# A change to a kernel

A Trainium2 kernel in Tile. Each change is traced through the code before it is run; then its result is given, and at the end why.

## The inputs

From the reference program:

~~~python
D_MODEL = 1024
BATCH = 1
SEQ = 256
DEPTH = 2
CHUNK = 64
D_POOL = D_MODEL // 4
POOL_WINDOWS = (2, 4, 8, 16)
N_POOL_GROUPS = len(POOL_WINDOWS)
POOL_GROUP = D_POOL // N_POOL_GROUPS
D_GMLP = 3 * D_MODEL // 8
GMLP_HEADS = 4
GMLP_HEAD_DIM = D_GMLP // GMLP_HEADS
GMLP_BLOCK = 128
D_CONV = D_MODEL - D_POOL - D_GMLP
CONV_WIDTH = 31
D_MIX = D_POOL + D_GMLP + D_CONV
D_IN = D_POOL + 2 * D_GMLP + 2 * D_CONV
D_FF = 2816
N_EXPERTS = 8
TOP_K = 2
D_FF_EXPERT = 3584
N_DENSE = (DEPTH + 1) // 2
N_MOE = DEPTH // 2
EPS = 1e-6
HEAD_DIM = 64
SWA_Q_HEADS = 8
SWA_KV_HEADS = 2
SWA_G = SWA_Q_HEADS // SWA_KV_HEADS
DSA_Q_HEADS = 8
DSA_KV_HEADS = 1
DSA_G = DSA_Q_HEADS // DSA_KV_HEADS
IDX_HEADS = 8
IDX_DIM = 32
TOPK_MAX = 256
WINDOW = 128
BLOCK = 128
ROPE_THETA = 10000.0
PLE_DIM = 256
MIX_WIDTH = (SWA_Q_HEADS + DSA_Q_HEADS) * HEAD_DIM
D_FF_2 = -(-(8 * D_MODEL) // (3 * 256)) * 256
DN_ALPHA = (2 * DEPTH) ** 0.25
DN_BETA = (8 * DEPTH) ** -0.25
LN_EPS = 1e-5
def setup_inputs(seed=0):
    out = dict(first_inputs(seed))
    for name, value in second_inputs(seed + 1).items():
        if name != "x":
            out[name + "_2"] = value
    return out
def setup_inputs(seed=0):
    import zlib
    import numpy as np
    out = dict(_drawn_inputs(seed))
    spreads = {}
    factors = {'attn_sinks_2': 8.0, 'idx_k_g_2': 8.0, 'idx_k_b_2': 8.0}
    for name, (base, spread) in spreads.items():
        noise = np.random.default_rng([zlib.crc32(name.encode()), seed]).standard_normal(out[name].shape)
        drawn = base * np.exp(spread * noise) if base else spread * noise
        out[name] = __import__('jax').numpy.asarray(drawn.astype(out[name].dtype))
    for name, factor in factors.items():
        out[name] = (out[name] * factor).astype(out[name].dtype)
    return out
~~~

## The kernel

This version passes the check below. Parts that the changes do not touch are left out, as marked.

~~~python
import numpy as np
from contextlib import ExitStack
import concourse.bass as bass
import concourse.tile as tile
from concourse import mybir
F32 = mybir.dt.float32
F32R = mybir.dt.float32r
BF16 = mybir.dt.bfloat16
I32 = mybir.dt.int32
AF = mybir.ActivationFunctionType
ALU = mybir.AluOpType
AX = mybir.AxisListType
T = 256
D = 1024
KD = 8
CH = 2048
NP = 12
FF = 2816
NFF = FF // 256
EXPERTS = 8
FE = 3584
NE = FE // 512
DEPTH = 2
WIN_OUT = (424, 512, 256, 512)
HEADS_A = (0, 4, 1, 5, 2, 6, 3, 7)
RMS_EPS = 1e-6
LN_EPS = 1e-5
ALPHA = float((2 * DEPTH) ** 0.25)
NEG = -1e30
# ... lines 30 to 32 left out
MAGIC = 12582912.0
def _ws(w, groups):
    k, n = w.shape
    t = w.reshape(k // 128, 128, n // 128, 128)
    return np.stack([
        np.concatenate([t[:, :, g, :].transpose(1, 0, 2) for g in grp], axis=2).reshape(128, -1)
        for grp in groups
    ])
def _ts(w, kt):
    k, n = w.shape
    return np.ascontiguousarray(
        w.reshape(k // (128 * kt), kt, 128, n).transpose(0, 2, 1, 3).reshape(-1, 128, kt * n))
def _cols(v):
    return v.reshape(-1, 128).T
def prep(i):
# ... lines 48 to 68 left out
    m["fd"] = _ts(a["ffn_wd"][0], 2)
    moe = np.empty((EXPERTS, NE, 6, 128, CH), np.float32)
    for s, nm in ((0, "moe_wg"), (2, "moe_wu")):
        w = a[nm][0].reshape(EXPERTS, 2, 4, 128, NE, 512)
        moe[:, :, s:s + 2] = w.transpose(0, 4, 1, 3, 2, 5).reshape(EXPERTS, NE, 2, 128, CH)
    w = a["moe_wd"][0].reshape(EXPERTS, NE, 2, 2, 128, D)
    moe[:, :, 4:6] = w.transpose(0, 1, 2, 4, 3, 5).reshape(EXPERTS, NE, 2, 128, CH)
    m["moe"] = moe.reshape(EXPERTS * NE * 6, 128, CH)
    m["router"] = np.ascontiguousarray(a["moe_router"][0].reshape(8, 128, 8).transpose(1, 0, 2).reshape(128, 64))
    cuts = np.cumsum([512, 128, 128, 512, 64, 64, 256, 32])
    for l in range(DEPTH):
# ... lines 80 to 90 left out
        m[f"gd{l}"] = _ts(a["w_down_2"][l], 2)
        pg = a["w_pg_2"][l]
        m[f"pg{l}"] = np.concatenate([_ts(pg[:, :512], 4), _ts(pg[:, 512:], 4)])
        m[f"pp{l}"] = _ts(a["w_pp_2"][l], 2)
        m[f"pT{l}"] = np.ascontiguousarray(a["p_2"][l, 0].reshape(256, 2, 128).transpose(2, 1, 0).reshape(128, 512))
    m["rows"] = np.concatenate(
        [a["norm1_g"][0], a["norm2_g"][0], a["norm1_g"][1], a["norm2_g"][1], a["final_g"],
         a["ln_in_g_2"], a["ln_in_b_2"]]
        + [a[n][l] for l in range(DEPTH) for n in ("ln1_g_2", "ln1_b_2", "ln2_g_2", "ln2_b_2")]
    ).reshape(15, D)
    m["small"] = np.concatenate(
        [a[n][l] for l in range(DEPTH) for n in ("gm_norm_g",)]
        + [a["attn_sinks_2"][l] for l in range(DEPTH)]
        + [a[n][l] for l in range(DEPTH) for n in ("idx_k_g_2", "idx_k_b_2")]).reshape(1, -1)
    m["pos"] = np.ascontiguousarray(a["positions_2"].reshape(2, 128).T)
    f = np.float32
    ident = np.eye(128, dtype=f)
# ... lines 108 to 121 left out
C_ID, C_CAUS, C_PREV, C_WIN, C_INV, C_IOTA, C_TRI = 0, 128, 256, 512, 544, 576, 832
ROW = {n: i for i, n in enumerate(
    ["n10", "n20", "n11", "n21", "final", "lnig", "lnib"]
    + [f"{n}{l}" for l in range(DEPTH) for n in ("ln1g", "ln1b", "ln2g", "ln2b")])}
class Net:
    def __init__(self, tc, I, out, ctx, stop=None):
        self.tc, self.nc, self.I, self.out, self.stop = tc, tc.nc, I, out, stop
        nc = self.nc
        P = lambda n, b, **k: ctx.enter_context(tc.tile_pool(name=n, bufs=b, **k))
        self.raws = P("raws", 4)
        self.whs = P("whs", 4)
        self.wls = P("wls", 4)
        self.cp = P("cp", 1)
        self.bcp = P("bcp", 2)
        self.st = P("st", 4)
        self.xs = P("xs", 2)
        self.act = P("act", 1)
        self.acc = P("acc", 4, space=bass.MemoryType.PSUM)
        self.wps = P("wps", 4, space=bass.MemoryType.PSUM)
        self.alt = 0
        cpt = lambda shape, dt, n: self.cp.tile(shape, dt, tag=n, name=n)
        self.x = cpt([128, 2, D], F32, "x")
        self.const = cpt([128, 960], F32, "const")
        self.ident = cpt([128, 128], F32, "ident")
        self.mhalf = cpt([128, 2], F32, "mhalf")
        self.small = cpt([128, 912], F32, "small")
        self.identr = cpt([128, 128], F32R, "identr")
        self.identb = cpt([128, 128], BF16, "identb")
        self.maskb = cpt([128, 256], BF16, "maskb")
        self.tri = cpt([128, 256], BF16, "tri")
        nc.vector.memset(self.mhalf, -0.5)
        self.after = ()
        for h in range(2):
            nc.sync.dma_start(self.x[:, 0, h * 512:h * 512 + 512], I["x"][0][:, h * 512:h * 512 + 512])
        self.first_row = self.row("n10")
        nc.sync.dma_start(self.ident, I["const"][:, C_ID:C_ID + 128])
        nc.sync.dma_start(self.x[:, 1], I["x"][1])
    def load_small(self):
        nc = self.nc
        nc.scalar.dma_start(self.const, self.I["const"])
        nc.vector.tensor_copy(self.identr, self.ident)
        nc.scalar.dma_start(self.small, self.I["small"].to_broadcast([128, 912]))
        nc.vector.tensor_copy(self.tri[:, :128], self.const[:, C_TRI:C_TRI + 128])
        nc.vector.memset(self.tri[:, 128:], 1.0)
        nc.vector.tensor_copy(self.identb, self.ident)
        nc.vector.tensor_copy(self.maskb, self.const[:, C_PREV:C_PREV + 256])
    def load(self, src):
        F = src.shape[-1]
        raw = self.raws.tile([128, CH], F32, tag="raw", name="raw")
        self.nc.sync.dma_start(raw[:, :F], src)
        return raw[:, :F]
    def split(self, raw):
        nc = self.nc
        F = raw.shape[-1]
        h = self.whs.tile([128, CH], F32R, tag="wh", name="wh")
        lo = self.wls.tile([128, CH], F32R, tag="wl", name="wl")
        with ExitStack() as e:
            for i in self.after:
                e.enter_context(self.tc.issue_after(i.ins))
            nc.scalar.activation(h[:, :F], raw, AF.Copy)
            nc.vector.tensor_tensor(lo[:, :F], raw, h[:, :F].bitcast(F32), op=ALU.subtract)
        return h[:, :F], lo[:, :F]
    def wchunk(self, src, cols):
        h, lo = self.split(self.load(src))
        v = lambda t: t.rearrange("p (k c) -> p k c", c=cols)
        return v(h), v(lo)
    def mm3(self, ps, a, b, start, stop):
        mm = self.nc.tensor.matmul
        mm(ps, a[0], b[0], start=start, stop=False)
        mm(ps, a[0], b[1], start=False, stop=False)
        mm(ps, a[1], b[0], start=False, stop=stop)
    def ws(self, ps, w, c0, xt, k0=0, first=True, last=True):
        n = w[0].shape[1]
        for k in range(n):
            self.mm3(ps, [t[:, k, c0:c0 + 128] for t in w], [t[:, k0 + k] for t in xt],
                     first and k == 0, last and k == n - 1)
    def tsm(self, ps, w, c0, n, xt, blk, k0, first, last, ks=None):
        kk = range(w[0].shape[1]) if ks is None else ks
        for j, k in enumerate(kk):
            self.mm3(ps, [t[:, k0 + k, blk * 128:blk * 128 + 128] for t in xt],
                     [t[:, k, c0:c0 + n] for t in w],
                     first and j == 0, last and j == len(kk) - 1)
    def pw(self):
        return self.wps.tile([128, 512], F32, tag="w", name="w")
    def pacc(self):
        return self.acc.tile([128, 512], F32, tag="acc", name="acc")
    def row(self, n):
        t = self.bcp.tile([128, D], F32, tag="row", name="row")
        i = ROW[n]
        self.nc.scalar.dma_start(t, self.I["rows"][i:i + 1, :].to_broadcast([128, D]))
        return t
    def hl(self, H, L, ps, scale=None, bias=None):
        nc = self.nc
        if scale is None and bias is None:
            i = nc.scalar.activation(H, ps, AF.Copy)
            j = nc.vector.tensor_tensor(L, ps, H.bitcast(F32), op=ALU.subtract)
        elif scale is not None:
            i = nc.scalar.activation(H, ps, AF.Copy, scale=scale)
            j = nc.vector.scalar_tensor_tensor(L, ps, scale, H.bitcast(F32), op0=ALU.mult, op1=ALU.subtract)
        else:
            i = nc.scalar.activation(H, ps, AF.Identity, bias=bias)
            j = nc.vector.scalar_tensor_tensor(L, ps, bias, H.bitcast(F32), op0=ALU.add, op1=ALU.subtract)
        return i, j
    def to_fm(self, src, xt, blk, kts):
        nc = self.nc
        for g in range(0, len(kts), 4):
            n = min(4, len(kts) - g)
            ps = self.pw()
            for j in range(n):
                nc.tensor.transpose(ps[:, j * 128:(j + 1) * 128], src[:, (g + j) * 128:(g + j + 1) * 128], self.ident)
            sl = (slice(None), slice(kts[g], kts[g] + n), slice(blk * 128, blk * 128 + 128))
            r = self.hl(xt[0][sl], xt[1][sl], ps[:, :n * 128].rearrange("p (k t) -> p k t", t=128))
        return r
    def new_xt(self):
        return (self.act.tile([128, KD, T], F32R, tag="xtH", name="xtH"),
                self.act.tile([128, KD, T], F32R, tag="xtL", name="xtL"))
    def rstd(self, var, eps):
        nc = self.nc
        v = self.st.tile([128, 1], F32, tag="ve", name="ve")
        nc.vector.tensor_scalar(v, var, eps, None, op0=ALU.add)
        r = self.st.tile([128, 1], F32, tag="rs", name="rs")
        nc.gpsimd.tensor_tensor(r, v, self.mhalf[:, :1], op=ALU.pow)
        return r
    def rms(self, src, g, out=None):
        nc = self.nc
        xs = self.xs.tile([128, D], F32, tag="xs", name="xs")
        ss = self.st.tile([128, 2], F32, tag="ss", name="ss")
        for h in range(2):
            s = slice(h * 512, h * 512 + 512)
            nc.scalar.activation(xs[:, s], src[:, s], AF.Square, scale=1.0 / 32.0, accum_out=ss[:, h:h + 1])
        ms = self.st.tile([128, 1], F32, tag="ms", name="ms")
        nc.vector.tensor_tensor(ms, ss[:, 0:1], ss[:, 1:2], op=ALU.add)
        r = self.rstd(ms, RMS_EPS)
        for h in range(2):
            s = slice(h * 512, h * 512 + 512)
            nc.vector.scalar_tensor_tensor((xs if out is None else out)[:, s], src[:, s], r, g[:, s], op0=ALU.mult, op1=ALU.mult)
        return xs
    def stats(self, src, n):
        nc = self.nc
        q = -(-n // 512)
        bs = self.st.tile([128, q, 6], F32, tag="bs", name="bs")
        for j in range(q):
            nc.vector.bn_stats(bs[:, j], src[:, j * 512:min(n, j * 512 + 512)])
        mv = self.st.tile([128, 2], F32, tag="mv", name="mv")
        nc.vector.bn_aggr(mv, bs)
        return mv
    def ln(self, src, g, b, out):
        nc = self.nc
        mv = self.stats(src, D)
        r = self.rstd(mv[:, 1:2], LN_EPS)
        t = self.xs.tile([128, D], F32, tag="xs", name="xs")
        for h in range(2):
            s = slice(h * 512, h * 512 + 512)
            nc.vector.scalar_tensor_tensor(t[:, s], src[:, s], mv[:, 0:1], g[:, s], op0=ALU.subtract, op1=ALU.mult)
            nc.vector.scalar_tensor_tensor(out[:, s], t[:, s], r, b[:, s], op0=ALU.mult, op1=ALU.add)
        return out
    def dump(self, name, ap):
        if self.stop == name:
            self.nc.sync.dma_start(self.out, ap)
            return True
        return False
    def mixers(self, l, xt, norm):
        nc, tc, I = self.nc, self.tc, self.I
        with tc.tile_pool(name=f"mx{l}", bufs=1) as mp, tc.tile_pool(name=f"mx2{l}", bufs=2) as mp2:
            cols = mp.tile([128, 111], F32, tag="cols", name="cols")
            gws = mp.tile([128, 4, 128], F32, tag="gws", name="gws")
            pwt = mp.tile([128, 2, 128], F32, tag="pwt", name="pwt")
            hc = mp.tile([128, 3, 286], F32, tag="hc", name="hc")
            ca = mp.tile([128, 3, 256], F32, tag="ca", name="ca")
            yt = (mp.tile([128, KD, T], F32R, tag="yH", name="yH"), mp.tile([128, KD, T], F32R, tag="yL", name="yL"))
            av = mp.tile([128, 2, 16 + T], F32, tag="av", name="av")
            u = mp.tile([128, 2, 384], F32, tag="u", name="u")
            vn = mp.tile([128, 2, 384], F32, tag="vn", name="vn")
            norm(0)
            nc.scalar.dma_start(cols, I[f"cols{l}"])
            dw = lambda c, k: cols[:, c * 31 + k:c * 31 + k + 1]
            col = lambda base, c: cols[:, base + c:base + c + 1]
            gm_g = self.small[:, 384 * l:384 * l + 384]
            wv = []
            def v_part(b):
                if not b:
                    wv[:] = [self.wchunk(I[f"wv{l}"][c], 384) for c in range(2)]
                ps = self.pw()
                for c in range(2):
                    self.tsm(ps[:, :384], wv[c], 0, 384, xt, b, 4 * c, c == 0, c == 1)
                sq = mp2.tile([128, 384], F32, tag="tmp", name="sq")
                ss = self.st.tile([128, 1], F32, tag="ms", name="ms")
                nc.scalar.activation(sq, ps[:, :384], AF.Square, scale=float(384 ** -0.5), accum_out=ss)
                r = self.rstd(ss, RMS_EPS)
                nc.vector.scalar_tensor_tensor(vn[:, b], ps[:, :384], r, gm_g, op0=ALU.mult, op1=ALU.mult)
# ... lines 312 to 322 left out
            def tap(c, k):
                if k == 30:
                    nc.vector.tensor_scalar(ca[:, c], hc[:, c, 30:286], dw(c, 30), col(93, c), op0=ALU.mult, op1=ALU.add)
                else:
                    nc.vector.scalar_tensor_tensor(ca[:, c], hc[:, c, k:k + 256], dw(c, k), ca[:, c], op0=ALU.mult, op1=ALU.add)
            def fill(n):
                for _ in range(n):
                    cs = [c for c in left if left[c]]
                    if not cs:
                        return
                    c = max(cs, key=lambda c: len(left[c]) - 3 * (c == fill.last))
                    fill.last = c
                    tap(c, left[c].pop(0))
            fill.last = None
            def pe_taps(c):
                ps = pst[c // 2][:, (c % 2) * 256:(c % 2) * 256 + 256]
                for k in range(NP):
                    d = mp2.tile([128, 128], F32, tag="dg", name="dg", bufs=4)
                    nc.scalar.activation(d, self.ident, AF.Copy, scale=dw(c, k))
                    nc.tensor.matmul(ps, d, hc[:, c, k:k + 256], start=k == 0, stop=k == NP - 1)
                nc.vector.tensor_tensor(ca[:, c], ca[:, c], ps, op=ALU.add)
            def glu(c, w):
                ps = self.pw()
                for j in range(2):
                    self.ws(ps[:, j * 256:j * 256 + 256], w, j * 128, xt)
                if c == 3:
                    nc.scalar.activation(av[:, :, 16:], ps.rearrange("p (j t) -> p j t", j=2), AF.Copy)
                    return
                th = mp2.tile([128, 512], F32, tag="tmp", name="th")
                nc.scalar.activation(th[:, :256], ps[:, :256], AF.Tanh, scale=0.5)
                nc.scalar.activation(th[:, 256:], ps[:, 256:], AF.Copy, scale=0.5)
                nc.vector.scalar_tensor_tensor(hc[:, c, 30:286], th[:, :256], 1.0, th[:, 256:], op0=ALU.add, op1=ALU.mult)
                left[c] = list(range(30, NP - 1, -1))
# ... lines 356 to 378 left out
            for b in range(2):
# ... lines 380 to 382 left out
                yb = mp2.tile([128, 384], F32, tag="tmp", name="yb")
# ... lines 384 to 390 left out
            py = mp.tile([128, 2, T], F32, tag="py", name="py")
            s2 = mp.tile([128, 2, 16 + T], F32, tag="s2", name="s2")
            s4 = mp.tile([128, 2, 16 + T], F32, tag="s4", name="s4")
            E = nc.gpsimd
# ... lines 395 to 398 left out
            s8 = mp.tile([128, 16 + T], F32, tag="s8", name="s8")
            E.memset(s8[:, 0:16], 0.0)
            E.tensor_tensor(s8[:, 16:], s4[:, 1, 16:], s4[:, 1, 12:12 + T], op=ALU.add)
            s16 = mp.tile([128, T], F32, tag="s16", name="s16")
# ... lines 403 to 416 left out
            sw = mp.tile([128, 3, T], F32, tag="sw", name="sw")
            st = (mp.tile([128, 3, T], F32R, tag="sH", name="sH"), mp.tile([128, 3, T], F32R, tag="sL", name="sL"))
            wpw = self.wchunk(I[f"wpw{l}"][0], 384)
            for b in range(2):
# ... lines 421 to 426 left out
                nt = mp2.tile([128, 384], F32, tag="tmp", name="nt")
# ... lines 428 to 435 left out
            def out_part(c, ks, first, last):
                for b in range(2):
                    for h in range(2):
                        self.tsm(acc[b][h], wo[c], h * 512, 512, yt, b, 2 * c, first, last, ks=ks)
# ... lines 440 to 455 left out
    def ffn(self, nm, xt, first_ts=False, after=()):
        nc, I = self.nc, self.I
        acc = [[self.pacc() for _ in range(2)] for _ in range(2)]
        pend = None
        def down(b, i, hd, wd):
            for h in range(2):
                self.tsm(acc[b][h], wd, h * 512, 512, hd, b, 0, i == 0, i == NFF - 1)
        for i in range(NFF):
            s = self.fh.tile([128, 512], F32, tag="fs", name="fs")
            hd = (self.fh.tile([128, 2, T], F32R, tag="fH", name="fH"), self.fh.tile([128, 2, T], F32R, tag="fL", name="fL"))
# ... lines 466 to 489 left out
            if i:
                self.after = ()
            if pend:
                down(0, *pend)
                if i < NFF - 1:
                    down(1, *pend)
            last, pend = pend, (i, hd, wd)
        down(0, *pend)
        down(1, *last)
        down(1, *pend)
        return acc
    def dense(self):
        nc, tc = self.nc, self.tc
        g = self.row("n20")
        xt = self.new_xt()
        for b in range(2):
            last = self.to_fm(self.rms(self.x[:, b], g), xt, b, list(range(8)))
        with tc.tile_pool(name="fh1", bufs=2) as self.fh:
            acc = self.ffn(("fg", "fu", "fd"), xt, True, last)
            for b in range(2):
                for h in range(2):
                    s = slice(h * 512, h * 512 + 512)
                    nc.vector.tensor_tensor(self.x[:, b, s], self.x[:, b, s], acc[b][h], op=ALU.add)
    def route(self, rp, g):
        nc, I = self.nc, self.I
        hT = (self.act.tile([128, 2, D], F32R, tag="xtH", name="hTH"), self.act.tile([128, 2, D], F32R, tag="xtL", name="hTL"))
        rt = rp.tile([128, 8, 8], F32, tag="rt", name="rt")
        nc.scalar.dma_start(rt, I["router"].rearrange("p (k e) -> p k e", k=8))
        gate = rp.tile([128, 2, 8], F32, tag="gate", name="gate")
        mask = rp.tile([128, 2, 8], BF16, tag="mask", name="mask")
        pos = rp.tile([128, 2, 8], F32, tag="pos", name="pos")
        m2 = rp.tile([128, 2, 8], F32, tag="m2", name="m2")
        nc.vector.memset(m2, 3e38)
        for b in range(2):
            h = self.rms(self.x[:, b], g)
            xT = self.xg.tile([128, 8, 128], F32, tag="xg", name="xTf")
            for q in range(2):
                ps = self.pw()
                for j in range(4):
                    nc.tensor.transpose(ps[:, j * 128:j * 128 + 128], h[:, (4 * q + j) * 128:(4 * q + j) * 128 + 128], self.ident)
                o = xT[:, 4 * q:4 * q + 4].rearrange("p k t -> p (k t)")
                if q:
                    nc.vector.tensor_copy(o, ps)
                else:
                    nc.scalar.activation(o, ps, AF.Copy)
            ps = self.pw()
            for k in range(8):
                nc.tensor.matmul(ps[0:8, 0:128], rt[:, k], xT[:, k], start=k == 0, stop=k == 7)
            lT = rp.tile([8, 128], F32, tag="lT", name="lT")
            nc.vector.tensor_copy(lT, ps[0:8, 0:128])
            nc.tensor.transpose(ps[:, 128:136], lT, self.ident[0:8, 0:8])
            lg = rp.tile([128, 8], F32, tag="lg", name="lg")
            nc.vector.tensor_copy(lg, ps[:, 128:136])
            nc.scalar.activation(hT[0][:, b], h, AF.Copy)
            m8 = rp.tile([128, 8], F32, tag="m8", name="m8")
            nc.vector.max(m8, lg)
            nc.vector.tensor_copy(m2[:, b, 0:2], m8[:, 0:2])
            rest = rp.tile([128, 8], F32, tag="rest", name="rest")
            nc.vector.match_replace(rest, m2[:, b], lg, -3e38)
            mk = rp.tile([128, 8], F32, tag="mk", name="mk")
            nc.vector.tensor_tensor(mk, rest, lg, op=ALU.not_equal)
            nc.vector.tensor_copy(mask[:, b], mk)
            ps2 = self.pw()
            for j in range(b):
                nc.tensor.matmul(ps2[:, 0:8], self.tri[:, 128:256], mask[:, j], start=j == 0, stop=False)
            nc.tensor.matmul(ps2[:, 0:8], self.tri[:, 0:128], mask[:, b], start=b == 0, stop=True)
            nc.vector.tensor_scalar(pos[:, b], mk, -1e4, 1e4, op0=ALU.mult, op1=ALU.add)
            nc.vector.tensor_tensor(pos[:, b], pos[:, b], ps2[:, 0:8], op=ALU.add)
            nc.vector.tensor_tensor(hT[1][:, b], h, hT[0][:, b].bitcast(F32), op=ALU.subtract)
            nm = rp.tile([128, 1], F32, tag="nm", name="nm")
            nc.vector.tensor_scalar(nm, m8[:, 0:1], -1.0, None, op0=ALU.mult)
            nc.scalar.activation(lg, lg, AF.Exp, bias=nm)
            nc.vector.tensor_tensor(lg, lg, mk, op=ALU.mult)
            sm = rp.tile([128, 1], F32, tag="sm", name="sm")
            nc.vector.tensor_reduce(sm, lg, axis=AX.X, op=ALU.add)
            nc.vector.reciprocal(sm, sm)
            nc.vector.tensor_scalar(gate[:, b], lg, sm, None, op0=ALU.mult)
        ps = self.pw()
        for b in range(2):
            nc.tensor.matmul(ps[:, 0:8], self.tri[:, 128:256], mask[:, b], start=b == 0, stop=b == 1)
        cnt = rp.tile([1, 2], F32, tag="cnt", name="cnt")
        nc.vector.tensor_reduce(cnt[:, 0:1], ps[0:1, 0:8], axis=AX.X, op=ALU.max)
        cnti = rp.tile([1, 1], I32, tag="cnti", name="cnti")
        nc.vector.tensor_copy(cnti, cnt[:, 0:1])
        return hT, gate, pos, cnti
    def one_hot(self, pos, es, base):
        nc = self.nc
        n = len(es)
        S = self.sp.tile([128, 2, n, 128], F32R, tag="S", name="S")
        iota = self.const[:, C_IOTA + base:C_IOTA + base + 128]
        for b in range(2):
            for j, e in enumerate(es):
                nc.vector.tensor_scalar(S[:, b, j], iota, pos[:, b, e], None, op0=ALU.is_equal)
        ST = []
        for j in range(n):
            ps = self.wps.tile([128, 2, 128], F32R, tag="w", name="sT")
            for b in range(2):
                nc.tensor.transpose(ps[:, b], S[:, b, j], self.identr)
            t = self.sp.tile([128, 2, 128], F32R, tag="ST", name="ST", bufs=4)
            nc.scalar.activation(t, ps.bitcast(F32), AF.Copy)
            ST.append(t)
        return S, ST
    def gather(self, hT, S):
        nc = self.nc
        n = S.shape[2] * 128
        xg = self.xg.tile([128, 2, 8, n], F32R, tag="xg", name="xg")
        for k in range(8):
            ps = self.pw()
            for i in range(2):
                for b in range(2):
                    nc.tensor.matmul(ps[:, i * n:i * n + n], hT[i][:, b, k * 128:k * 128 + 128],
                                     S[:, b].rearrange("p j s -> p (j s)"), start=b == 0, stop=b == 1)
            o = xg[:, :, k, :]
            v = ps[:, :2 * n].rearrange("p (i s) -> p i s", i=2)
            if k % 4 == 3:
                nc.vector.tensor_copy(o, v)
            else:
                nc.scalar.activation(o, v, AF.Copy)
        return xg
    def expert(self, src, xg, j, ST, gate):
        nc = self.nc
        xt = [xg[:, i] for i in range(2)]
        sl = slice(j * 128, j * 128 + 128)
        acc = [self.pacc() for _ in range(2)]
        def up(i, s):
            ps = self.pw()
            for c in range(2):
                w = self.wchunk(src(i * 6 + s + c), 512)
                for k in range(4):
                    self.mm3(ps, [t[:, 4 * c + k, sl] for t in xt], [t[:, k] for t in w],
                             c == 0 and k == 0, c == 1 and k == 3)
            return ps
        def turn(sg):
            ps = self.pw()
            for m in range(4):
                nc.tensor.transpose(ps[:, m * 128:m * 128 + 128], sg[:, m * 128:m * 128 + 128], self.ident)
            hd = [self.fh.tile([128, 4, 128], F32R, tag=t, name=t) for t in ("fH", "fL")]
            self.hl(hd[0], hd[1], ps.rearrange("p (m t) -> p m t", m=4))
            return hd
        def down(i, hd):
            for c in range(2):
                wd = self.wchunk(src(i * 6 + 4 + c), D)
                for h in range(2):
                    for k in range(2):
                        self.mm3(acc[h], [t[:, 2 * c + k] for t in hd], [t[:, k, h * 512:h * 512 + 512] for t in wd],
                                 i == 0 and c == 0 and k == 0, i == NE - 1 and c == 1 and k == 1)
        sg = None
        for i in range(NE):
            pg = up(i, 0)
            sn = self.fh.tile([128, 512], F32, tag="fs", name="fs")
            nc.scalar.activation(sn, pg, AF.Silu)
            hd = turn(sg) if i else None
            pu = up(i, 2)
            nc.vector.tensor_tensor(sn, pu, sn, op=ALU.mult)
            if i:
                down(i - 1, hd)
            sg = sn
        down(NE - 1, turn(sg))
        y = [self.xs.tile([128, D], F32R, tag="xs", name=t) for t in ("yH", "yL")]
        for h in range(2):
            s = slice(h * 512, h * 512 + 512)
            self.hl(y[0][:, s], y[1][:, s], acc[h])
        for b in range(2):
            for h in range(2):
                s = slice(h * 512, h * 512 + 512)
                ps = self.pw()
                for i in range(2):
                    nc.tensor.matmul(ps, ST[:, b], y[i][:, s], start=i == 0, stop=i == 1)
                nc.vector.scalar_tensor_tensor(self.x[:, b, s], ps, gate(b), self.x[:, b, s], op0=ALU.mult, op1=ALU.add)
    def moe(self):
        nc, tc, I = self.nc, self.tc, self.I
        g, fin = self.row("n21"), self.row("final")
        with tc.tile_pool(name="rp", bufs=1) as rp, tc.tile_pool(name="xg", bufs=2) as self.xg, \
                tc.tile_pool(name="sp", bufs=2) as self.sp, tc.tile_pool(name="fh2", bufs=2) as self.fh:
            hT, gate, pos, cnti = self.route(rp, g)
            nxt = None
            for p in range(EXPERTS // 2):
                es = [slice(2 * p, 2 * p + 1), slice(2 * p + 1, 2 * p + 2)]
                if nxt is None:
                    S, ST = self.one_hot(pos, es, 0)
                    nxt = (self.gather(hT, S), ST)
                xg, ST = nxt
                for j in range(2):
                    e = 2 * p + j
                    if j == 1 and p < EXPERTS // 2 - 1:
                        S, ST2 = self.one_hot(pos, [slice(e + 1, e + 2), slice(e + 2, e + 3)], 0)
                        nxt = (self.gather(hT, S), ST2)
                    elif j == 1:
                        lnio = self.xg.tile([128, 2, D], F32, tag="xg", name="lnio")
                        for i, n in enumerate(("lnig", "lnib")):
                            nc.scalar.dma_start(lnio[:, i], I["rows"][ROW[n]:ROW[n] + 1, :].to_broadcast([128, D]))
                    self.expert(lambda c, e=e: I["moe"][e * NE * 6 + c], xg, j, ST[j], lambda b, e=e: gate[:, b, e:e + 1])
            most = nc.values_load(cnti[0:1, 0:1], min_val=0, max_val=T)
            with tc.If(most > 128):
                with tc.For_i(0, EXPERTS, 1) as e:
                    S, ST = self.one_hot(pos, [bass.ds(e, 1)], 128)
                    xg = self.gather(hT, S)
                    self.expert(lambda c: I["moe"][bass.ds(e * (NE * 6) + c, 1)].rearrange("o p c -> p (o c)"),
                                xg, 0, ST[0], lambda b: gate[:, b, bass.ds(e, 1)])
            if self.done("moe"):
                return
            self.w_h1 = [self.wchunk(I["h10"][c], 424) for c in range(2)]
            self.middle(fin, lnio[:, 0], lnio[:, 1])
    def middle(self, fin, g, o):
        for b in range(2):
            self.rms(self.x[:, b], fin, self.x[:, b])
            self.ln(self.x[:, b], g, o, self.x[:, b])
    def rope_tables(self):
        nc = self.nc
        pos = self.cp.tile([128, 2], I32, tag="pos", name="pos")
        nc.scalar.dma_start(pos, self.I["pos"])
        pf = self.st.tile([128, 2], F32, tag="pf", name="pf")
        nc.vector.tensor_copy(pf, pos)
        self.cos = self.cp.tile([128, 2, 32], F32, tag="cos", name="cos")
        self.sin = self.cp.tile([128, 2, 32], F32, tag="sin", name="sin")
        half_pi = self.st.tile([128, 1], F32, tag="hp", name="hp")
        nc.vector.memset(half_pi, float(np.pi / 2))
        t = lambda n: self.st.tile([128, 2, 32], F32, tag=n, name=n, bufs=1)
# ... lines 708 to 711 left out
        nc.vector.tensor_scalar(k, k, -MAGIC, None, op0=ALU.add)
        src = ang
        for c in (TWO_PI_1, TWO_PI_2, TWO_PI_3):
            nc.vector.scalar_tensor_tensor(r, k, -c, src, op0=ALU.mult, op1=ALU.add)
            src = r
        nc.vector.tensor_scalar(r, r, 3.1415925, -3.1415925, op0=ALU.min, op1=ALU.max)
        nc.scalar.activation(self.sin, r, AF.Sin)
        nc.vector.scalar_tensor_tensor(r, r, -1.0, r, op0=ALU.mult, op1=ALU.max)
        nc.scalar.activation(self.cos, r, AF.Sin, scale=-1.0, bias=half_pi)
    def rope(self, out, src, n, d, b):
        nc = self.nc
        h = d // 2
        st = 32 // h
        v = lambda t: t.rearrange("p (n s h) -> p n s h", n=n, s=2)
        cs = self.cos[:, b, ::st].unsqueeze(1)
        sn = self.sin[:, b, ::st].unsqueeze(1).to_broadcast([128, n, h])
        t = self.ap.tile([128, 512], F32, tag="rl", name="rt")[:, :n * d]
        s4, o4, t4 = v(src), v(out), v(t)
        for i in range(2):
            nc.vector.tensor_tensor(o4[:, :, i], s4[:, :, i], cs.to_broadcast([128, n, h]), op=ALU.mult)
            nc.vector.tensor_tensor(t4[:, :, i], s4[:, :, 1 - i], sn, op=ALU.mult)
        nc.vector.tensor_tensor(o4[:, :, 0], o4[:, :, 0], t4[:, :, 0], op=ALU.subtract)
        nc.vector.tensor_tensor(o4[:, :, 1], o4[:, :, 1], t4[:, :, 1], op=ALU.add)
    def turn(self, out, src, n, b):
        nc = self.nc
        ps = self.pw()
        for j in range(n):
            nc.tensor.transpose(ps[:, j * 128:j * 128 + 128], src[:, j * 128:j * 128 + 128], self.ident)
        nc.scalar.activation(out[:, :, b * 128:b * 128 + 128], ps[:, :n * 128].rearrange("p (n t) -> p n t", n=n), AF.Copy)
    def scores(self, qT, kT, b, M, sinks):
# ... lines 742 to 744 left out
        S = self.ap.tile([128, 8, 256], F32, tag="S", name="S")
        st = lambda n: self.st.tile([128, 8], F32, tag=n, name=n)
        mx, sm, nm, rc = st("mx"), st("sm"), st("nm"), st("rc")
        banks = []
        for g in range(0, 4, nh):
            ps = [self.pacc() for _ in range(2)]
            for hf in range(2):
                nc.tensor.matmul(ps[hf], self.identb, M.unsqueeze(1).to_broadcast([128, nh, nk]), start=True, stop=False)
            for j in range(nh):
                for hf in range(2):
                    r = slice(64 * hf, 64 * hf + 64)
                    nc.tensor.matmul(ps[hf][:, j * nk:j * nk + nk], qT[r, g + j, b * 128:b * 128 + 128], kT[r, 0, 0:nk],
                                     start=False, stop=j == nh - 1)
            for hf in range(2):
# ... lines 759 to 761 left out
                banks.append((h0, v))
        if sinks is not None:
            nc.vector.scalar_tensor_tensor(mx, mx, 0.125, sinks, op0=ALU.mult, op1=ALU.max)
            nc.vector.tensor_scalar(nm, mx, -1.0, None, op0=ALU.mult)
        else:
            nc.vector.tensor_scalar(nm, mx, -0.125, None, op0=ALU.mult)
        for h0, v in banks:
            for j in range(nh):
                h = h0 + j
                nc.scalar.activation(S[:, h, :nk], v[:, j], AF.Exp, bias=nm[:, h:h + 1], scale=0.125, accum_out=sm[:, h:h + 1])
        if sinks is not None:
            es = st("es")
            nc.vector.tensor_tensor(es, sinks, nm, op=ALU.add)
            nc.scalar.activation(es, es, AF.Exp)
            nc.vector.tensor_tensor(sm, sm, es, op=ALU.add)
        nc.vector.reciprocal(rc, sm)
        return S, rc
    def values(self, kind, S, rc, v, b, mix):
        nc = self.nc
        nk = 128 * (b + 1)
        po = self.pw()
        for hf in range(2):
            for j in range(4):
                h = 4 * hf + j
                nc.vector.tensor_scalar(S[:, h, :nk], S[:, h, :nk], rc[:, h:h + 1], None, op0=ALU.mult)
            pT = self.ap.tile([128, 2, 512], F32, tag="pT", name="pT")
            for t in range(b + 1):
                ps = self.pw()
                for j in range(4):
                    nc.tensor.transpose(ps[:, j * 128:j * 128 + 128], S[:, 4 * hf + j, t * 128:t * 128 + 128], self.ident)
                if t:
                    nc.vector.tensor_copy(pT[:, t], ps)
                else:
                    nc.scalar.activation(pT[:, t], ps, AF.Copy)
            for t in range(b + 1):
                nc.tensor.matmul(po[64 * hf:64 * hf + 64, :], v[hf][:, t], pT[:, t], start=t == 0, stop=t == b)
        sl = (slice(None), slice(4 * kind, 4 * kind + 4), slice(b * 128, b * 128 + 128))
        self.hl(mix[0][sl], mix[1][sl], po.rearrange("p (j t) -> p j t", j=4))
    def proj(self, nm, widths, xt, ws=None):
        ws = ws or [self.wchunk(self.I[nm][c], widths) for c in range(self.I[nm].shape[0])]
        kt = 8 // len(ws)
        ps = [self.pw() for _ in range(2)]
        for b in range(2):
            for c, w in enumerate(ws):
                self.tsm(ps[b][:, :widths], w, 0, widths, xt, b, c * kt, c == 0, c == len(ws) - 1)
        return ps
    def select(self, qT, kT, wi, b, idx):
# ... lines 809 to 818 left out
        for q in range(4):
            rl = ap.tile([128, 512], F32, tag="rl", name="rl")
# ... lines 821 to 829 left out
        w = ap.tile([128, 256], F32, tag="wk", name="wk", bufs=1)[:, :nk]
        cur = a
        for _ in range(8):
            m8 = self.st.tile([128, 8], F32, tag="m8", name="m8")
# ... lines 834 to 837 left out
        m = ap.tile([128, 256], BF16, tag="md", name="md")[:, :nk]
# ... lines 839 to 842 left out
    def gate_part(self, l, base):
        nc = self.nc
        pT = self.ap.tile([128, 512], F32, tag="rl", name="pTr")
        nc.scalar.dma_start(pT, self.I[f"pT{l}"])
        pt = [self.ap.tile([128, 2, T], F32R, tag="ro", name=t) for t in ("pH", "pL")]
        self.hl(pt[0], pt[1], pT.rearrange("p (k t) -> p k t", k=2))
        w = self.wchunk(self.I[f"pp{l}"][0], D)
        for b in range(2):
            for h in range(2):
                ps = self.pw()
                self.tsm(ps, w, h * 512, 512, pt, b, 0, True, True)
                nc.scalar.activation(base[:, b, h * 512:h * 512 + 512], ps, AF.Copy, scale=0.5)
    def attention(self, l, xt, base):
        nc = self.nc
        ap = self.ap
        one = lambda shape, n: ap.tile(shape, F32, tag=n, name=n, bufs=1)
# ... lines 859 to 863 left out
        ro = lambda n: ap.tile([128, 512], F32, tag="ro", name=n)
        ps = self.proj(f"h1{l}", 424, xt, self.w_h1)
        self.gate_part(l, base)
        self.after = ()
        for b in range(2):
# ... lines 869 to 872 left out
            kn = self.st.tile([128, 32], F32, tag="kn", name="kn", bufs=2)
# ... lines 874 to 887 left out
        ps = self.proj(f"h3{l}", 256, xt)
# ... lines 889 to 893 left out
        ps = self.proj(f"h4{l}", 512, xt)
# ... lines 895 to 902 left out
        ps = self.proj(f"h2{l}", 512, xt)
# ... lines 904 to 912 left out
        acc = [[self.pacc() for _ in range(2)] for _ in range(2)]
# ... lines 914 to 926 left out
    def add_norm(self, src, scale, acc, g, o, out):
        nc = self.nc
        pre = self.xs.tile([128, D], F32, tag="xs", name="pre")
        bs = self.st.tile([128, 2, 6], F32, tag="bs", name="bs")
# ... lines 931 to 937 left out
        mv = self.st.tile([128, 2], F32, tag="mv", name="mv")
# ... lines 939 to 944 left out
    def hybrid(self, l, xt):
        nc, tc, I = self.nc, self.tc, self.I
        with tc.tile_pool(name=f"pl{l}", bufs=1) as pl:
            base = pl.tile([128, 2, D], F32, tag="base", name="base")
            g, o = self.row(f"ln1g{l}"), self.row(f"ln1b{l}")
            with tc.tile_pool(name=f"ap{l}", bufs=2) as self.ap:
# ... lines 951 to 956 left out
            with tc.tile_pool(name=f"fh{l + 3}", bufs=2) as self.fh:
                for h in range(2):
                    s = slice(h * 512, h * 512 + 512)
                    ws = w0 if h == 0 else [self.wchunk(I[f"pg{l}"][2 * h + c], 512) for c in range(2)]
                    for b in range(2):
# ... lines 962 to 964 left out
                        th = self.fh.tile([128, 512], F32, tag="fs", name="th")
# ... lines 966 to 977 left out
    def block2(self):
        self.rope_tables()
        for l in range(DEPTH):
            xt = self.new_xt()
            for b in range(2):
                self.after = self.to_fm(self.x[:, b], xt, b, list(range(8)))
            self.hybrid(l, xt)
            if self.done(f"hyb{l}"):
                return
    def done(self, name):
        if self.stop != name:
            return False
        for b in range(2):
            self.nc.sync.dma_start(self.out[b * 128:b * 128 + 128, :], self.x[:, b])
        return True
# ... lines 993 to 996 left out
            def norm(b):
                self.last = self.to_fm(self.rms(self.x[:, b], g), xt, b, list(range(8)))
                if l == 0 and b == 0:
                    self.load_small()
# ... lines 1001 to 1012 left out
def build(tc, I, out, stop=None):
    with ExitStack() as ctx:
        n = Net(tc, I, out, ctx, stop)
        if n.block1():
            return
        n.block2()
OUTS = [((1, T, D), "float32")]
def kernel(**inputs):
    import concourse.bacc as bacc
    from concourse.bass_utils import run_bass_kernel_spmd
    nc = bacc.Bacc("TRN2", target_bir_lowering=False, num_devices=1)
    arrays = prep(inputs)
    I = {n: nc.dram_tensor(n, a.shape, mybir.dt.from_np(a.dtype), kind="ExternalInput").ap() for n, a in arrays.items()}
    out = nc.dram_tensor("out", (T, D), F32, kind="ExternalOutput").ap()
    with tile.TileContext(nc) as tc:
        build(tc, I, out)
    r = run_bass_kernel_spmd(nc, [arrays], core_ids=[0])
    return r.results[0]["out"].reshape(1, T, D)
~~~

## The check

Each version is built for the chip and then run in the instruction-level simulator with its race detector on. The run must end, and the outputs must be finite and agree with the reference within bounds. A version can fail by a data race, a semaphore race, a deadlock, NaN or inf, wrong values, a read of memory that it has not written, or a refusal by the build. The simulator fills memory that was never written with NaN and refuses most reads of bytes that still belong to an earlier tile. Tile gives a tile its slot at its first write; tiles of one tag take their slots in the order in which the code first writes them, while other ready work may be reordered; a deadlock over slots is found when the kernel is built. The race detector takes semaphore waits and drains, with what follows from them, as order. Queue order serves between TensorE's matmuls and transposes, except in the row-tile case below; on another engine it does not order a compute instruction's write after an earlier compute instruction's read, whatever the distance. It also counts as data races, when nothing orders them, two engines on one PSUM bank and 32-partition quadrant, reads included; two matmuls from different row tiles of one tiling mode into one bank and quadrant; and two Pool instructions in which different Q7 cores both read or both write the same 16 partitions, the cores being counted from each operand's start partition. A wait on an engine's compute instruction covers its earlier compute instructions. Most reads of SBUF or PSUM bytes last written under another tensor's name are refused, padding included.

## Change 1, to the kernel above

~~~diff
--- before.py
+++ after.py
@@ -151,6 +151,7 @@
         self.tri = cpt([128, 256], BF16, "tri")
         nc.vector.memset(self.mhalf, -0.5)
         self.after = ()
+        self.ch = CH
         for h in range(2):
             nc.sync.dma_start(self.x[:, 0, h * 512:h * 512 + 512], I["x"][0][:, h * 512:h * 512 + 512])
         self.first_row = self.row("n10")
@@ -167,14 +168,14 @@
         nc.vector.tensor_copy(self.maskb, self.const[:, C_PREV:C_PREV + 256])
     def load(self, src):
         F = src.shape[-1]
-        raw = self.raws.tile([128, CH], F32, tag="raw", name="raw")
+        raw = self.raws.tile([128, self.ch], F32, tag="raw", name="raw")
         self.nc.sync.dma_start(raw[:, :F], src)
         return raw[:, :F]
     def split(self, raw):
         nc = self.nc
         F = raw.shape[-1]
-        h = self.whs.tile([128, CH], F32R, tag="wh", name="wh")
-        lo = self.wls.tile([128, CH], F32R, tag="wl", name="wl")
+        h = self.whs.tile([128, self.ch], F32R, tag="wh", name="wh")
+        lo = self.wls.tile([128, self.ch], F32R, tag="wl", name="wl")
         with ExitStack() as e:
             for i in self.after:
                 e.enter_context(self.tc.issue_after(i.ins))
@@ -606,18 +607,22 @@
             else:
                 nc.scalar.activation(o, v, AF.Copy)
         return xg
-    def expert(self, src, xg, j, ST, gate):
-        nc = self.nc
-        xt = [xg[:, i] for i in range(2)]
-        sl = slice(j * 128, j * 128 + 128)
-        acc = [self.pacc() for _ in range(2)]
-        def up(i, s):
+    def experts(self, jobs):
+        nc = self.nc
+        pend = None
+        def piece(src, base, c):
+            q, r = divmod(c, CH // self.ch)
+            return src(base + q)[:, r * self.ch:r * self.ch + self.ch]
+        def up(job, i, s):
+            src, xg, j, _, _ = job
             ps = self.pw()
-            for c in range(2):
-                w = self.wchunk(src(i * 6 + s + c), 512)
-                for k in range(4):
-                    self.mm3(ps, [t[:, 4 * c + k, sl] for t in xt], [t[:, k] for t in w],
-                             c == 0 and k == 0, c == 1 and k == 3)
+            n = self.ch // 512
+            for c in range(8 // n):
+                w = self.wchunk(piece(src, i * 6 + s, c), 512)
+                for k in range(n):
+                    kk = n * c + k
+                    self.mm3(ps, [xg[:, q, kk, j * 128:j * 128 + 128] for q in range(2)], [t[:, k] for t in w],
+                             kk == 0, kk == 7)
             return ps
         def turn(sg):
             ps = self.pw()
@@ -626,70 +631,82 @@
             hd = [self.fh.tile([128, 4, 128], F32R, tag=t, name=t) for t in ("fH", "fL")]
             self.hl(hd[0], hd[1], ps.rearrange("p (m t) -> p m t", m=4))
             return hd
-        def down(i, hd):
-            for c in range(2):
-                wd = self.wchunk(src(i * 6 + 4 + c), D)
+        def down(job, i, acc, hd):
+            n = self.ch // D
+            for c in range(4 // n):
+                wd = self.wchunk(piece(job[0], i * 6 + 4, c), D)
                 for h in range(2):
-                    for k in range(2):
-                        self.mm3(acc[h], [t[:, 2 * c + k] for t in hd], [t[:, k, h * 512:h * 512 + 512] for t in wd],
-                                 i == 0 and c == 0 and k == 0, i == NE - 1 and c == 1 and k == 1)
-        sg = None
-        for i in range(NE):
-            pg = up(i, 0)
-            sn = self.fh.tile([128, 512], F32, tag="fs", name="fs")
-            nc.scalar.activation(sn, pg, AF.Silu)
-            hd = turn(sg) if i else None
-            pu = up(i, 2)
-            nc.vector.tensor_tensor(sn, pu, sn, op=ALU.mult)
-            if i:
-                down(i - 1, hd)
-            sg = sn
-        down(NE - 1, turn(sg))
-        y = [self.xs.tile([128, D], F32R, tag="xs", name=t) for t in ("yH", "yL")]
-        for h in range(2):
-            s = slice(h * 512, h * 512 + 512)
-            self.hl(y[0][:, s], y[1][:, s], acc[h])
-        for b in range(2):
+                    for k in range(n):
+                        kk = n * c + k
+                        self.mm3(acc[h], [t[:, kk] for t in hd], [t[:, k, h * 512:h * 512 + 512] for t in wd],
+                                 i == 0 and kk == 0, i == NE - 1 and kk == 3)
+            if i < NE - 1:
+                return
+            y = [self.xs.tile([128, D], F32R, tag="xs", name=t) for t in ("yH", "yL")]
             for h in range(2):
                 s = slice(h * 512, h * 512 + 512)
-                ps = self.pw()
-                for i in range(2):
-                    nc.tensor.matmul(ps, ST[:, b], y[i][:, s], start=i == 0, stop=i == 1)
-                nc.vector.scalar_tensor_tensor(self.x[:, b, s], ps, gate(b), self.x[:, b, s], op0=ALU.mult, op1=ALU.add)
+                self.hl(y[0][:, s], y[1][:, s], acc[h])
+            _, _, _, ST, gate = job
+            for b in range(2):
+                for h in range(2):
+                    s = slice(h * 512, h * 512 + 512)
+                    ps = self.pw()
+                    for q in range(2):
+                        nc.tensor.matmul(ps, ST[:, b], y[q][:, s], start=q == 0, stop=q == 1)
+                    nc.vector.scalar_tensor_tensor(self.x[:, b, s], ps, gate(b), self.x[:, b, s], op0=ALU.mult, op1=ALU.add)
+        for job in jobs:
+            acc = [self.pacc() for _ in range(2)]
+            for i in range(NE):
+                pg = up(job, i, 0)
+                sn = self.fh.tile([128, 512], F32, tag="fs", name="fs")
+                nc.scalar.activation(sn, pg, AF.Silu)
+                hd = turn(pend[3]) if pend else None
+                pu = up(job, i, 2)
+                nc.vector.tensor_tensor(sn, pu, sn, op=ALU.mult)
+                if pend:
+                    down(*pend[:3], hd)
+                pend = (job, i, acc, sn)
+        down(*pend[:3], turn(pend[3]))
     def moe(self):
         nc, tc, I = self.nc, self.tc, self.I
         g, fin = self.row("n21"), self.row("final")
-        with tc.tile_pool(name="rp", bufs=1) as rp, tc.tile_pool(name="xg", bufs=2) as self.xg, \
-                tc.tile_pool(name="sp", bufs=2) as self.sp, tc.tile_pool(name="fh2", bufs=2) as self.fh:
-            hT, gate, pos, cnti = self.route(rp, g)
-            nxt = None
-            for p in range(EXPERTS // 2):
-                es = [slice(2 * p, 2 * p + 1), slice(2 * p + 1, 2 * p + 2)]
-                if nxt is None:
-                    S, ST = self.one_hot(pos, es, 0)
-                    nxt = (self.gather(hT, S), ST)
-                xg, ST = nxt
-                for j in range(2):
-                    e = 2 * p + j
-                    if j == 1 and p < EXPERTS // 2 - 1:
-                        S, ST2 = self.one_hot(pos, [slice(e + 1, e + 2), slice(e + 2, e + 3)], 0)
-                        nxt = (self.gather(hT, S), ST2)
-                    elif j == 1:
-                        lnio = self.xg.tile([128, 2, D], F32, tag="xg", name="lnio")
-                        for i, n in enumerate(("lnig", "lnib")):
-                            nc.scalar.dma_start(lnio[:, i], I["rows"][ROW[n]:ROW[n] + 1, :].to_broadcast([128, D]))
-                    self.expert(lambda c, e=e: I["moe"][e * NE * 6 + c], xg, j, ST[j], lambda b, e=e: gate[:, b, e:e + 1])
-            most = nc.values_load(cnti[0:1, 0:1], min_val=0, max_val=T)
-            with tc.If(most > 128):
-                with tc.For_i(0, EXPERTS, 1) as e:
-                    S, ST = self.one_hot(pos, [bass.ds(e, 1)], 128)
-                    xg = self.gather(hT, S)
-                    self.expert(lambda c: I["moe"][bass.ds(e * (NE * 6) + c, 1)].rearrange("o p c -> p (o c)"),
-                                xg, 0, ST[0], lambda b: gate[:, b, bass.ds(e, 1)])
-            if self.done("moe"):
-                return
+        with tc.tile_pool(name="rp", bufs=1) as rp, tc.tile_pool(name="sp", bufs=2) as self.sp, \
+                tc.tile_pool(name="fh2", bufs=2) as self.fh:
+            with tc.tile_pool(name="xg", bufs=2) as self.xg:
+                hT, gate, pos, cnti = self.route(rp, g)
+                def pair(p):
+                    S, ST = self.one_hot(pos, [slice(2 * p + j, 2 * p + j + 1) for j in range(2)], 0)
+                    return self.gather(hT, S), ST
+                def jobs():
+                    nxt = pair(0)
+                    for e in range(EXPERTS):
+                        p, j = divmod(e, 2)
+                        if j == 0:
+                            xg, ST = nxt
+                        elif p < EXPERTS // 2 - 1:
+                            nxt = pair(p + 1)
+                        yield (lambda c, e=e: I["moe"][e * NE * 6 + c]), xg, j, ST[j], (lambda b, e=e: gate[:, b, e:e + 1])
+                self.experts(jobs())
             self.w_h1 = [self.wchunk(I["h10"][c], 424) for c in range(2)]
-            self.middle(fin, lnio[:, 0], lnio[:, 1])
+            with tc.tile_pool(name="fb", bufs=1) as fb:
+                lnio = fb.tile([128, 2, D], F32, tag="lnio", name="lnio")
+                for i, n in enumerate(("lnig", "lnib")):
+                    nc.scalar.dma_start(lnio[:, i], I["rows"][ROW[n]:ROW[n] + 1, :].to_broadcast([128, D]))
+                kept = self.raws, self.whs, self.wls
+                self.raws = self.whs = self.wls = self.xg = fb
+                self.ch = CH // 2
+                most = nc.values_load(cnti[0:1, 0:1], min_val=0, max_val=T)
+                with tc.If(most > 128):
+                    with tc.For_i(0, EXPERTS, 1) as e:
+                        S, ST = self.one_hot(pos, [bass.ds(e, 1)], 128)
+                        xg = self.gather(hT, S)
+                        self.experts([(lambda c: I["moe"][bass.ds(e * (NE * 6) + c, 1)].rearrange("o p c -> p (o c)"),
+                                       xg, 0, ST[0], lambda b: gate[:, b, bass.ds(e, 1)])])
+                self.raws, self.whs, self.wls = kept
+                self.ch = CH
+                if self.done("moe"):
+                    return
+                self.middle(fin, lnio[:, 0], lnio[:, 1])
     def middle(self, fin, g, o):
         for b in range(2):
             self.rms(self.x[:, b], fin, self.x[:, b])
~~~

### Trace

1. The hunks, in order.
- `__init__`: adds `self.ch = CH` (2048).
- `load`, `split`: tags `raw`, `wh`, `wl` are sized by `self.ch`.
- `expert` becomes `experts(jobs)`: `piece` slices the weight chunks, `up` loops over `8 // n` pieces. Touches tags `w`, `raw`, `wh`, `wl`, `xg`.
- `down`: loops over `4 // n` pieces and takes in the epilogue (`y` on tag `xs`, the `ST` matmuls, the update of `self.x`). `pend` now crosses from one expert to the next. Touches `acc`, `fs`, `fH`, `fL`.
- `moe`: pool `xg` becomes an inner pool; `jobs()` traces `pair(p+1)` at odd `e`; `w_h1` moves ahead of the `If`; new pool `fb` (bufs=1) holds `lnio` and, inside the `If`, `raw`, `wh`, `wl`, `xg` with `self.ch = 1024`.

2. Indices with `self.ch = 2048`. `divmod(c, 1)` gives `q = c, r = 0`, the whole chunk. In `up`, `n = 4`, `c` in 0..1, `kk = 4c + k` runs 0..7; start at `kk == 0`, stop at `kk == 7`. In `down`, `n = 2`, `kk = 2c + k` runs 0..3; start at `i == 0 and kk == 0` for each `h`, and `acc[0]`, `acc[1]` are separate tiles, so separate banks. Chunk numbers are `i*6 + s + q` and `i*6 + 4 + q`, at most 41.

3. Indices with `self.ch = 1024`. `prep` lays a gate/up chunk out as 4 k-tiles of 512 and a down chunk as 2 k-tiles of 1024. In `up`, `n = 2`, `c` in 0..3: `c = 0` is chunk 0, columns 0:1024, `kk` 0,1; `c = 1` is chunk 0, columns 1024:2048, `kk` 2,3; `c = 3` is chunk 1, second half, `kk` 6,7. So `kk = 4q + 2r + k`, the k-tile held there. In `down`, `n = 1`: `c = 2` is chunk 5, first half, `kk = 2`; in general `kk = 2q + r`. The last piece ends at column 2048, the chunk's width.

4. Does `pend` pair the right objects across experts? Job 0, `i = 0`: `pend` is None, no `turn`. Job 0, `i = 6` leaves `pend = (job0, 6, acc0, sn)`. Job 1, `i = 0`: `up`, Silu into a new `fs`, `turn(pend[3])`, `up`, then `down(job0, 6, acc0, hd)`, which runs job 0's epilogue with `_, _, _, ST, gate = job` from `pend`, not from the loop variable. After job 7, `down(*pend[:3], turn(pend[3]))` closes it. The lambdas bind `e=e`. Experts still add into `self.x` in the order 0..7.

5. Can a tag run out of slots in the pipelined loop?
- `acc`, 4 slots: job 1's pair is first written in `down(job1, 0, ...)` at `i = 1`; `acc0` was last read by `self.hl(y[0]..., acc[h])` at `i = 0`. At most 2 + 2 tiles.
- `fs`, 2 slots: the pending `sn` and the new one. The third is written a trip later, after `turn` has read the first. `pair` takes no `fs`.
- `fH`, `fL`, 2 slots each: one `hd` per trip, read by `down` in the same trip.
- `w`, 4 slots: `pg` is freed by the Silu, the `turn` tile by `hl`, `pu` by `tensor_tensor(sn, pu, sn)`, all traced before `down`. Each epilogue `ps` has its reader on the next line.
- `xs`, 2 slots: `yH`, `yL`; the previous pair was last read one expert earlier.

6. Do the delayed epilogues starve `ST` (bufs=4) or `xg` (bufs=2)? `pair(0)` writes ST0, ST1; `pair(1)` at `e = 1` writes ST2, ST3 while ST0 is still pending: four live, four slots. `pair(2)` at `e = 3` needs two free. ST0 was read in job 1's trip 0 and ST1 in job 2's trip 0, both traced before the generator resumes for `e = 3`. `pair(3)` at `e = 5` likewise follows the reads of ST2 (job 3) and ST3 (job 4). For `xg`: the two `xTf` tiles are done in `route`; `pair(2)` needs the slot of pair 0, whose last reader is `up(job1, 6, 2)`, traced earlier. No tile waits on a reader traced after it.

7. `w_h1` ahead of the `If`. It is traced while `self.ch` is 2048 and the pools are the outer ones; each chunk is 4 × 424 = 1696 columns, within 2048. It holds 2 of 4 `wh` and 2 of 4 `wl` slots until `self.proj(f"h1{l}", 424, xt, self.w_h1)`. Could the `If` body need those slots? `self.raws = self.whs = self.wls = self.xg = fb` sends all its weight tiles to `fb`, and `self.raws, self.whs, self.wls = kept` with `self.ch = CH` restores both before `middle`. The calls between in `hybrid` and `attention` are partly left out; the state they start from, two slots held, is the state after `middle` before the change.

8. One slot per tag in `fb`. `up` and `down` each call `wchunk` once per `c` and trace all its `mm3` before the next call, so one `raw`, one `wh`, one `wl` are live. `raw` is freed by `tensor_tensor(lo, raw, h...)`; the next `wh` waits on matmuls whose other operands (`xg`, `hd`) and outputs were written earlier. One `xg` tile is made per trip. The tags `lnio`, `raw`, `wh`, `wl`, `xg` are distinct. With a single job, the body ends in the closing `down`, so nothing is pending at the back-edge.

9. Space per partition. Pool `xg` held 2 × (2·8·256·4) = 32768 bytes and is closed before `fb` opens. `fb` holds `lnio` 8192, `raw`, `wh`, `wl` 4096 each, `xg` 2·8·128·4 = 8192: 28672 bytes. The peak does not grow. PSUM pools are untouched.

10. Who writes the new names before they are read? `lnio[:, 0]` and `lnio[:, 1]` are each filled over 128 × 1024 by the two `nc.scalar.dma_start` calls, outside the `If`, so `middle` finds them written whether or not the branch runs. `raw[:, :F]` has `F = 1024`, the full tile, and `h`, `lo` are written over the same range. `gather` writes `xg[:, :, k, :]` for all 8 `k`. `hT` lives in `act`; `gate`, `pos`, `cnti` live in `rp`, still open. `fb` can take the bytes of the closed `xg` pool, whose last readers are job 7's `up` matmuls; both are pool tiles, and Tile releases a tile only after all its accessors, which orders the `lnio` write behind those reads.

11. Operand legality. The DMAs are fp32 to fp32 on SP and ACT, with no cast. The half-chunk source has contiguous rows of 4096 bytes over 128 partitions. The `If` body now issues 7 × 12 = 84 DMAs with a dynamic `bass.ds` offset in place of 42, over the same 42 offset expressions; the Trainium skill does not say what limit applies to that, and no printed line shows a refusal.

12. Weighing. Indices agree with the layout in both chunk sizes, every tag has its slots freed by earlier-traced readers, space shrinks, and no fault was found. The riskiest new accesses are the ST writes of `pair(p + 1)`, held at exactly four live tiles by `bufs=4` and `down(*pend[:3], hd)`, and the `lnio` DMA into bytes freed by pool `xg`, closed by its being a tile from `fb.tile(...)`. What remains is the builder's handling of the larger dynamic body. The forecast is a pass.

Verdict before the run: it passes the check (chance of passing: 80 in 100).

### Result

The version passed the check.

## Why change 1 passed

A near version deadlocked:

~~~text
DeadlockException: Deadlock detected!
Tile row_12143 (needed by I-12144, InstDMACopy from kernel.py::211) is waiting for a slot of tag 'row' (without tag= or offset=, a tile's tag is its name) of pool 'bcp' (bufs=2); all of that tag's slots are held by row_12141, row_3619.
Tile wh_11156 (needed by I-11081, BassTileConditionalBlock from kernel.py::686) is waiting for a slot of tag 'wh' (without tag= or offset=, a tile's tag is its name) of pool 'whs' (bufs=4); only 2 of that tag's slots are held (by wh_11057, wh_11063), but this control-flow block can't start until as many are free as its body uses.
[cut]
~~~

From that version to this one (the hunks that bear on the fault; 5 others are left out):

~~~diff
--- before.py
+++ after.py
@@ -663,34 +671,41 @@
         nc, tc, I = self.nc, self.tc, self.I
         g, fin = self.row("n21"), self.row("final")
-        with tc.tile_pool(name="rp", bufs=1) as rp, tc.tile_pool(name="xg", bufs=2) as self.xg, \
-                tc.tile_pool(name="sp", bufs=2) as self.sp, tc.tile_pool(name="fh2", bufs=2) as self.fh:
-            hT, gate, pos, cnti = self.route(rp, g)
-            def pair(p):
-                S, ST = self.one_hot(pos, [slice(2 * p + j, 2 * p + j + 1) for j in range(2)], 0)
-                return self.gather(hT, S), ST
-            def jobs():
-                nxt = pair(0)
-                for e in range(EXPERTS):
-                    p, j = divmod(e, 2)
-                    if j == 0:
-                        xg, ST = nxt
-                    elif p < EXPERTS // 2 - 1:
-                        nxt = pair(p + 1)
-                    yield (lambda c, e=e: I["moe"][e * NE * 6 + c]), xg, j, ST[j], (lambda b, e=e: gate[:, b, e:e + 1])
-            self.experts(jobs())
-            lnio = self.xg.tile([128, 2, D], F32, tag="xg", name="lnio")
-            for i, n in enumerate(("lnig", "lnib")):
-                nc.scalar.dma_start(lnio[:, i], I["rows"][ROW[n]:ROW[n] + 1, :].to_broadcast([128, D]))
+        with tc.tile_pool(name="rp", bufs=1) as rp, tc.tile_pool(name="sp", bufs=2) as self.sp, \
+                tc.tile_pool(name="fh2", bufs=2) as self.fh:
+            with tc.tile_pool(name="xg", bufs=2) as self.xg:
+                hT, gate, pos, cnti = self.route(rp, g)
+                def pair(p):
+                    S, ST = self.one_hot(pos, [slice(2 * p + j, 2 * p + j + 1) for j in range(2)], 0)
+                    return self.gather(hT, S), ST
+                def jobs():
+                    nxt = pair(0)
+                    for e in range(EXPERTS):
+                        p, j = divmod(e, 2)
+                        if j == 0:
+                            xg, ST = nxt
+                        elif p < EXPERTS // 2 - 1:
+                            nxt = pair(p + 1)
+                        yield (lambda c, e=e: I["moe"][e * NE * 6 + c]), xg, j, ST[j], (lambda b, e=e: gate[:, b, e:e + 1])
+                self.experts(jobs())
             self.w_h1 = [self.wchunk(I["h10"][c], 424) for c in range(2)]
-            most = nc.values_load(cnti[0:1, 0:1], min_val=0, max_val=T)
-            with tc.If(most > 128):
-                with tc.For_i(0, EXPERTS, 1) as e:
-                    S, ST = self.one_hot(pos, [bass.ds(e, 1)], 128)
-                    xg = self.gather(hT, S)
-                    self.experts([(lambda c: I["moe"][bass.ds(e * (NE * 6) + c, 1)].rearrange("o p c -> p (o c)"),
-                                   xg, 0, ST[0], lambda b: gate[:, b, bass.ds(e, 1)])])
-            if self.done("moe"):
-                return
-            self.middle(fin, lnio[:, 0], lnio[:, 1])
+            with tc.tile_pool(name="fb", bufs=1) as fb:
+                lnio = fb.tile([128, 2, D], F32, tag="lnio", name="lnio")
+                for i, n in enumerate(("lnig", "lnib")):
+                    nc.scalar.dma_start(lnio[:, i], I["rows"][ROW[n]:ROW[n] + 1, :].to_broadcast([128, D]))
+                kept = self.raws, self.whs, self.wls
+                self.raws = self.whs = self.wls = self.xg = fb
+                self.ch = CH // 2
+                most = nc.values_load(cnti[0:1, 0:1], min_val=0, max_val=T)
+                with tc.If(most > 128):
+                    with tc.For_i(0, EXPERTS, 1) as e:
+                        S, ST = self.one_hot(pos, [bass.ds(e, 1)], 128)
+                        xg = self.gather(hT, S)
+                        self.experts([(lambda c: I["moe"][bass.ds(e * (NE * 6) + c, 1)].rearrange("o p c -> p (o c)"),
+                                       xg, 0, ST[0], lambda b: gate[:, b, bass.ds(e, 1)])])
+                self.raws, self.whs, self.wls = kept
+                self.ch = CH
+                if self.done("moe"):
+                    return
+                self.middle(fin, lnio[:, 0], lnio[:, 1])
     def middle(self, fin, g, o):
         for b in range(2):
~~~

The easiest place to break was `self.w_h1 = [self.wchunk(I["h10"][c], 424) for c in range(2)]`, now traced before `tc.If(most > 128)`. It holds 2 of the 4 `wh` slots, and 2 of the 4 `wl` slots, until `self.proj(f"h1{l}", 424, xt, self.w_h1)`, which comes after the branch.

The deciding rule comes from the near version's message: a control-flow block cannot start until as many slots of a tag are free as its body uses. There the body still drew `wh` from pool `whs`. I-11081 waited with 2 slots held by wh_11057 and wh_11063, by the printed code the two `w_h1` chunks, the only `wh` tiles written before the block whose readers follow it. The body therefore needed more than the 2 free slots. The wait of row_12143 is likely downstream. The deadlock was found at build, so no program reached a chip.

`self.raws = self.whs = self.wls = self.xg = fb` prevents this: the body's `raw`, `wh`, `wl` and `xg` tiles come from `fb`, where only tag `lnio` is held at entry. `self.raws, self.whs, self.wls = kept` restores the outer pools afterwards. The original kernel was protected by order, since `w_h1` came after the branch.

`fb` takes 8192 + 3 × 4096 + 8192 = 28672 bytes per partition, below the 32768 of the closed pool `xg`. Whether the test inputs take the branch is not shown.

The trace in hindsight. Step 7 decided it: it asked whether the `If` body needs the slots held by `w_h1` and closed with the rebinding to `fb`. It did not state the entry rule, and did not apply it to the body's other tags (`w`, `acc`, `xs`, `S`, `ST`, `fs`, `fH`, `fL`); step 12 ranked other accesses as riskier. Step 7 rested in part on left-out lines of `hybrid` and `attention`; step 10 rested on assumed builder behaviour for bytes of a closed pool. The result settles step 11's doubt for the build: 84 dynamic DMAs were accepted. Step 3's half-chunk indices count as not run unless the inputs take the branch, which is not shown.

To carry over. When a tile is moved to be written before a `tc.If` and read after it, list every tag the block's body allocates and check that the slots held across the block leave as many free as the body uses, or that the body draws from a separate pool.
